# A change to a kernel

A Trainium2 kernel in raw Bass. Each change is traced through the code before it is run; then its result is given, and at the end why.

## The inputs

From the reference program:

~~~python
D_MODEL = 1024
BATCH = 1
SEQ = 256
DEPTH = 2
GRID_W = 64
CTX_LEN = 256
D_MIX = D_MODEL
CONF_W = D_MIX // 4
SCONV_W = D_MIX // 4
LRU_W = D_MIX // 2
MIX_HEAD_DIM = 64
MIX_HEADS = D_MIX // MIX_HEAD_DIM
CONF_K = 31
SCONV_K = 3
LRU_CONV_K = 4
CONF_PAD = ((CONF_K - 1) // 2, (CONF_K - 1) // 2)
SCONV_PAD = ((SCONV_K - 1) // 2, (SCONV_K - 1) // 2)
LRU_PAD = (LRU_CONV_K // 2, LRU_CONV_K - 1 - LRU_CONV_K // 2)
LRU_HEAD_DIM = 64
LRU_HEADS = LRU_W // LRU_HEAD_DIM
LRU_C = 8.0
D_FF = ((8 * D_MODEL // 3 + 127) // 128) * 128
N_EXPERTS = 8
TOP_K = 2
N_DENSE = (DEPTH + 1) // 2
N_MOE = DEPTH // 2
EPS = 1e-6
SPLITS = (CONF_W, 2 * CONF_W, 2 * CONF_W + SCONV_W, 2 * CONF_W + 2 * SCONV_W,
          2 * CONF_W + 3 * SCONV_W, 2 * CONF_W + 3 * SCONV_W + LRU_W)
W_IN_COLS = 2 * CONF_W + 3 * SCONV_W + 2 * LRU_W
C_X_START = SPLITS[4]
C_X_END = SPLITS[5]
kernel_name = 'hybrid_conformer_shortconv_rglru_moe_dit'
~~~

The reference program's inputs, by name, type and shape:

~~~text
x: float32 [1, 256, 1024]
c: float32 [1, 1024]
ctx: float32 [1, 256, 1024]
c_ctx: float32 [1024]
w_mod: float32 [2, 1024, 6144]
b_mod: float32 [2, 6144]
g_norm1: float32 [2, 1024]
g_norm2: float32 [2, 1024]
w_in: float32 [2, 1024, 2304]
conf_w: float32 [2, 31, 256]
conf_b: float32 [2, 256]
conf_ln_g: float32 [2, 256]
conf_ln_b: float32 [2, 256]
sconv_w: float32 [2, 3, 256]
lru_conv_w: float32 [2, 4, 512]
lru_conv_b: float32 [2, 512]
lru_wa: float32 [2, 2, 8, 64, 64]
lru_ba: float32 [2, 2, 512]
lru_wx: float32 [2, 2, 8, 64, 64]
lru_bx: float32 [2, 2, 512]
lru_lam: float32 [2, 2, 512]
g_mix: float32 [2, 1024]
w_out: float32 [2, 1024, 1024]
ffn_w1: float32 [1, 1024, 2816]
ffn_w3: float32 [1, 1024, 2816]
ffn_w2: float32 [1, 2816, 1024]
router_w: float32 [1, 1024, 8]
router_b: float32 [1, 8]
moe_w1: float32 [1, 8, 1024, 2816]
moe_w3: float32 [1, 8, 1024, 2816]
moe_w2: float32 [1, 8, 2816, 1024]
g_final: float32 [1024]
~~~

## The kernel

This version passes the check below. Parts that the changes do not touch are left out, as marked.

~~~python
import concourse.bass as bass
from concourse import mybir
from contextlib import ExitStack
F32 = mybir.dt.float32
F32R = mybir.dt.float32r
I32 = mybir.dt.int32
U32 = mybir.dt.uint32
ALU = mybir.AluOpType
ACT = mybir.ActivationFunctionType
AXX = mybir.AxisListType.X
P = 128
D = 1024
KD = D // P
NC = 256
NX = 256
T = NC + NX
GRID = 64
ROWS = NX // GRID
DFF = 2816
KF = DFF // P
KG = KF // 2
NE = 8
CAP = 128
MORE = 3
NT = 4
NS = NE - NT
TURNS = NE + MORE + 1
SCAP = 64
# ... lines 29 to 41 left out
SPL = 3
WIN_ORDER = [0, 1, 4, 3, 2, 5, 6, 7, 8]
NWIN, NWOUT = 9, 4
UP, DOWN = 2 * KF // 2, KF // 2
PER_EXPERT = UP + DOWN
# ... lines 47 to 53 left out
E_SLOT = [j % RING for j in range(PER_EXPERT)]
# ... lines 55 to 57 left out
assert len(UPC) == UP
PARTS = 6
W1_FIRST, W3_FIRST = (0, 8, 16), (4, 12, 19)
SILU_AT = {0: 3, 1: 3, 2: 11, 3: 11, 4: 18, 5: 19}
# ... lines 62 to 68 stand in the diff
X_DONE_AT = {0: 3, 1: 11, 2: 18}
X_W3_AT = {0: 7, 1: 15, 2: 21}
X_SILU_AT = {0: 2, 1: 9, 2: 16}
X_BEHIND = {j: (j + AHEAD,) if j + AHEAD < PER_EXPERT else () for j in range(PER_EXPERT)}
X_BEHIND.update({0: (), 1: (3,), 2: (4, 5)})
# ... lines 74 to 76 left out
X_BANK, TURN_BANK = 7, 6
# ... lines 78 to 143 left out
def program(nc, a, out, known, marks):
    def at(*name):
        return known[name] if known else 1
    ctx = ExitStack()
    with ctx:
# ... lines 149 to 151 left out
        def sb(name, shape, dt=F32):
            size = 4
            for s in shape[1:]:
                size *= s
            t = nc.alloc_sbuf_tensor_at(name, shape, dt, offset=cursor[0])
            cursor[0] += -(-size // 32) * 32
            return t
        ident = sb("ident", [P, P])
# ... lines 160 to 201 left out
        lm = sb("lm", [P, 4, T])
        cursor[0] = rest
        cursor[0] = rest
        f_hi = sb("f_hi", [P, KG, T], F32R)
# ... lines 206 to 213 stand in the diff
        gs = sb("gs", [P, 2, 512])
        hid = sb("hid", [P, 2, 512])
        hd_hi = sb("hd_hi", [P, KF, CAP], F32R)
        hd_lo = sb("hd_lo", [P, KF, CAP], F32R)
        y_hi = sb("y_hi", [P, D], F32R)
        y_lo = sb("y_lo", [P, D], F32R)
# ... lines 220 to 259 left out
        selTx = sb("selTx", [P, XGROUP, NX])
        assert cursor[0] <= nc.sbuf_usable_end, cursor[0]
        cursor[0] = gates_at
        before = sb("before", [P, P])
# ... lines 264 to 270 stand in the diff
        y_x = sb("y_x", [P, 256])
        assert cursor[0] <= gates_at + 16 * P * 4, cursor[0]
        cursor[0] = area
        hdx = sb("hdx", [P, 6, P])
        hcs = sb("hcs", [P, KD, SCAP])
        y_s = sb("y_s", [P, 512])
        sel_x, sel, sel_s = picks[:, :, 0:P], picks[:, :, P:2 * P], picks[:, :, 2 * P:3 * P]
        JOINT = slice(P - XCAP, 2 * P + SCAP)
        JW = XCAP + CAP + SCAP
        def gather_width(s):
            return CAP + SCAP if s else CAP
        def gathered(n, s):
            w = gather_width(s)
            return bank[GATHER_BANK[n % 3]][:, 0:2 * w].rearrange("p (k c) -> p k c", k=2)
# ... lines 285 to 290 left out
        bank = [ctx.enter_context(nc.psum_tensor(f"bank{i}", [P, 512], F32)) for i in range(8)]
        MOD, STAT = bank[6], bank[7]
        pe_done, act_done, dve_done, pool_done = sem("pe_done"), sem("act_done"), sem("dve_done"), sem("pool_done")
# ... lines 294 to 298 left out
        x_dve, x_act, x_pe = sem("x_dve"), sem("x_act"), sem("x_pe")
        s_dve, s_act, s_pe = sem("s_dve"), sem("s_act"), sem("s_pe")
# ... lines 301 to 346 left out
        pe_n, act_n, dve_n, pool_n = (Count(marks) for _ in range(4))
        fpe_n, fact_n, fdve_n = (Count(marks) for _ in range(3))
        xpe_n, xact_n, xdve_n = (Count(marks) for _ in range(3))
        spe_n, sact_n, sdve_n = (Count(marks) for _ in range(3))
# ... lines 351 to 390 left out
        def _(sp):
            def load(c):
# ... lines 393 to 396 left out
                if c[0] == "up":
                    dst = slot.rearrange("p (k w c) -> p k w c", k=KD, w=2)
                    f = P * (KG * c[1] + c[2])
                    for w, name in enumerate(("ffn_w1", "ffn_w3")):
                        src = a[name][0].rearrange("(k p) c -> p k c", p=P)[:, :, f:f + P]
                        sp.dma_start(dst[:, :, w, :], src).then_inc(raw_in[n % RAW], 16)
                else:
                    k = {"mod": 2, "down": KG}.get(c[0], KD)
                    dst = slot[:, 0:width(c)].rearrange("p (k c) -> p k c", k=k)
                    sp.dma_start(dst, weights(c)).then_inc(raw_in[n % RAW], 16)
            def gate_weights(l):
                for w, name in enumerate(("lru_wa", "lru_wx")):
                    for d in range(2):
                        src = a[name][l, d].rearrange("(t u) i j -> u i t j", u=2)
# ... lines 411 to 428 left out
            def expert_chunk(e, j, slot, landed):
                if j < UP:
                    m, k0, nk, c0, nc_ = UPC[j]
                    src = a[("moe_w1", "moe_w3")[m]][0].rearrange("e (k p) c -> (e k) p c", p=P)
                    src = src[bass.ds(e * KD + k0, nk), :, c0:c0 + nc_]
                    sp.dma_start(slot.rearrange("p (k c) -> p k c", k=nk), src.rearrange("k p c -> p k c"))\
                      .then_inc(landed[E_SLOT[j]], 16)
                else:
                    src = a["moe_w2"][0].rearrange("e (k p) c -> (e k) p c", p=P)
                    src = src[bass.ds(e * KF + 2 * (j - UP), 2), :, :]
# ... lines 439 to 441 left out
            last = {E_SLOT[j]: j for j in range(PER_EXPERT)}
# ... lines 443 to 601 left out
        def _(pe):
            def mm(dst, lhsT, rhs, first, last):
                return nc.tensor.matmul(dst, lhsT, rhs, start=first, stop=last)
# ... lines 605 to 644 left out
            def mean_square(l, w, ts, blocks):
                for d in blocks:
                    pe.wait_ge(act_done, at("sq", l, w, d))
                    for g in range(GROUPS):
                        tokens, cols = quarter(ts, g)
                        i = mm(STAT[32 * g:32 * g + 32, cols], ones_d[:, :].to_broadcast([P, 32]), sq[:, d % 2, tokens], d == 0, d == KD - 1)
                    i.then_inc(pe_done, pe_n("ms", l, w, d))
            def broadcast(dst, ts, done, count, *name):
                for g in range(GROUPS):
                    tokens, cols = quarter(ts, g)
# ... lines 655 to 712 left out
            def head_sums(l, ts, dst, blocks):
                for i8 in blocks:
                    pe.wait_ge(act_done, at("head_sq", l, i8))
                    for g in range(GROUPS):
                        tokens, cols = quarter(ts, g)
# ... lines 718 to 721 left out
            def head_factor(l, ts, i8):
                cols = head_cols(ts, i8 // 4)
# ... lines 724 to 730 left out
            for l in range(2):
# ... lines 732 to 751 left out
                for q in range(8):
# ... lines 753 to 776 left out
                    if q == 4:
                        pe.wait_ge(dve_done, at("conf_c", l, 1))
                        for v in range(2):
                            pe.wait_ge(act_done, at("conf_sq", l, v))
                            for g in range(GROUPS):
                                tokens, cols = quarter(ts, g)
# ... lines 783 to 825 left out
                def up_block(c, w, banks, k):
# ... lines 827 to 830 left out
                    if k == KD - 1:
                        i.then_inc(pe_done, pe_n("mm", ORD[c]))
                for g in range(2):
# ... lines 834 to 853 left out
                    for d in range(KD):
# ... lines 855 to 861 left out
                        i.then_inc(pe_done, pe_n("mm", ORD[c]))
# ... lines 863 to 871 left out
            i.then_inc(pe_done, pe_n("logit_rows"))
            def token_rows(t, half):
# ... lines 874 to 876 left out
                i.then_inc(pe_done, pe_n("ht", t, half))
# ... lines 878 to 882 left out
            i.then_inc(pe_done, pe_n("logits"))
# ... lines 884 to 888 left out
            i.then_inc(pe_done, pe_n("total"))
            token_rows(1, 1)
            mm(bank[7][:, RANK:RANK + NE], before[:, :], mask[:, 0, :], True, True)
            mm(bank[7][:, RANK + NE:RANK + 2 * NE], all1[:, :], mask[:, 0, :], True, False)
            i = mm(bank[7][:, RANK + NE:RANK + 2 * NE], before[:, :], mask[:, 1, :], False, True)
# ... lines 894 to 914 stand in the diff
                for d in blocks:
                    mm(dst(d), y_hi[:, P * d:P * d + P], selT[:, :], True, False)
                    i = mm(dst(d), y_lo[:, P * d:P * d + P], selT[:, :], False, not (x or s))
                if x:
                    for d in blocks:
                        i = mm(dst(d), y_x[:, P * (d % 2):P * (d % 2) + P], selTx[:, d // 2, :], False, not s)
                if s:
                    for d in blocks:
                        i = mm(dst(d), y_s[:, P * (d % 4):P * (d % 4) + P], selTs(d // 4), False, True)
                i.then_inc(done, count(*name))
            def x_mm(j):
                slot = raw[:, E_SLOT[j], :]
                pe.wait_ge(exp_in[E_SLOT[j]], e_arrived[j])
                if j < UP:
# ... lines 929 to 931 left out
                    if j in W1_FIRST[1:]:
                        pe.wait_ge(x_dve, at("x_hid", W1_FIRST.index(j) - 1))
# ... lines 934 to 941 left out
                else:
                    if j == UP:
                        pe.wait_ge(x_dve, at("x_hid", 2))
# ... lines 945 to 953 left out
            def turn_bank_free(j, de, ae, sd, sa, top, s):
# ... lines 955 to 959 left out
                if kind == "sel":
                    pe.wait_ge(act_done, at("e_selT") + ae)
                    pe.wait_ge(dve_done, at("e_slot_w") + de)
                elif kind == "t":
                    pe.wait_ge(dve_done, at("e_hd", n) + de)
                elif kind == "s_sel":
                    pe.wait_ge(s_dve, at("s_selT") + sd)
                elif kind == "s":
                    pe.wait_ge(s_act, at("s_hd", n) + sa)
                elif kind == "x_sel":
                    pe.wait_ge(x_dve, at("x_selT"))
                else:
                    pe.wait_ge(x_act, at("x_hd", n))
            def x_turn(n):
                pe.wait_ge(x_dve, at("x_hid", n))
                for t in range(2):
                    i = nc.tensor.transpose(bank[TURN_BANK][:, P * t:P * t + P], hidx[:, P * t:P * t + P], ident[:, :])
                i.then_inc(x_pe, xpe_n("x_turn", n))
            def s_turn(g, sd):
                pe.wait_ge(s_dve, at("s_hid", g) + sd)
                for t in range(4 if g < 2 else 3):
                    i = nc.tensor.transpose(bank[TURN_BANK][:, P * t:P * t + P], hid_s[:, P * t:P * t + P], ident[:, :])
# ... lines 982 to 990 stand in the diff
                slot = s_raw(j)
                if j == 0 and not first:
                    pe.wait_ge(s_act, at("s_y") - Ksa + sa)
                if j in W1_FIRST[1:]:
                    pe.wait_ge(s_act, at("s_silu", W1_FIRST.index(j) - 1) + sa)
                if j in W3_FIRST[1:]:
                    pe.wait_ge(s_dve, at("s_hid", W3_FIRST.index(j) - 1) + sd)
                if j == W3_FIRST[0]:
                    pe.wait_ge(dve_done, at("e_add", 1) + n * Kd)
# ... lines 1000 to 1020 left out
            def expert(turn_no, top=False, s=True):
                de, ae = turn_no * Kd, turn_no * Ka
                sd, sa = (turn_no * Ksd, turn_no * Ksa) if s else (0, 0)
                first, second = top, isinstance(turn_no, int) and turn_no == 1
                def turn(p):
                    pe.wait_ge(dve_done, at("e_hid", p) + de)
# ... lines 1027 to 1029 left out
                    i.then_inc(pe_done, pe_n("e_turn", p))
                def up(j):
                    m, k0, nk, c0, nc_ = UPC[j]
                    sl = j % SPL
                    if j in W1_FIRST[1:]:
                        pe.wait_ge(act_done, at("e_silu", 2 * W1_FIRST.index(j) - 1) + ae)
                    if j == W3_FIRST[0]:
                        pe.wait_ge(dve_done, at("e_add", KD - 1) + de)
                    elif j in W3_FIRST:
                        pe.wait_ge(dve_done, at("e_hid", 2 * W3_FIRST.index(j) - 1) + de)
                    if j < SPL and not s:
                        pe.wait_ge(m_dve, (turn_no - NT) * SPL + (j + 1))
                    elif j < SPL:
                        pe.wait_ge(dve_done, at("first_lo", j) if first else at("next_lo", j) - Kd + de)
                    else:
                        pe.wait_ge(dve_done, at("e_lo", j) + de)
                    for kk in range(nk):
                        for o in range(0, nc_, 512):
# ... lines 1048 to 1053 left out
                            if first and j == 1 and kk == 0:
                                i.then_inc(pe_done, pe_n("e_back", o // 512))
                    i.then_inc(pe_done, pe_n("e_mm", j))
                def down(j):
                    sl = j % SPL
                    if j == UP:
                        pe.wait_ge(dve_done, at("e_hid", PARTS - 1) + de)
                    pe.wait_ge(dve_done, at("e_lo", j) + de)
                    if (j - UP) % 2 == 0:
                        pe.wait_ge(dve_done, at("e_hd", (j - UP) // 2) + de)
                    for kk in range(2):
                        k = 2 * (j - UP) + kk
                        for half in range(2):
                            cols = slice(D * kk + 512 * half, D * kk + 512 * half + 512)
                            i = split_mm(bank[2 + half][:, :], (hd_hi[:, k, :], hd_lo[:, k, :]),
# ... lines 1069 to 1075 stand in the diff
                    if j < UP:
                        up(j)
                    else:
                        down(j)
                    if s:
                        s_mm(j, turn_no, first)
                    for x in X_BEHIND[j] if top else ():
                        x_mm(x)
                    if j == 0 and not first:
                        if second:
                            pe.wait_ge(x_act, at("x_y"))
                        pe.wait_ge(dve_done, at("e_y", 1) - Kd + de)
                        for odd in range(2):
                            back(range(odd, KD, 2), pe_done, pe_n, ("e_back", odd), x=second, s=s)
                    if j == SEL_AT:
                        pe.wait_ge(dve_done, at("e_add", 3) + de)
# ... lines 1092 to 1098 left out
                    for p in parts_at(TURN_AT, j):
                        turn_bank_free(j, de, ae, sd, sa, top, s)
                        turn(p)
                    for g in parts_at(S_TURN_AT, j) if s else ():
                        turn_bank_free(j, de, ae, sd, sa, top, s)
                        s_turn(g, sd)
                    for n in parts_at(X_TURN_AT, j) if top else ():
                        turn_bank_free(j, de, ae, sd, sa, top, s)
                        x_turn(n)
                    for n in GATHER_AT.get(j, ()):
                        if n == 0:
                            pe.wait_ge(dve_done, at("next_sel") + de)
                            if s:
# ... lines 1112 to 1136 stand in the diff
            marks[("per_expert", "pe")] = pe_n.n - n0
            marks[("per_s", "pe")] = spe_n.n - ns0
            pe_n.n, pe_n.again = n0, True
            spe_n.again = True
            expert(1)
            with pe.Fori(2, NT, 1) as e:
                expert(e)
            pe.wait_ge(s_dve, at("s_hc") + (NS - 1) * Ksd)
            pe.wait_ge(x_dve, at("again"))
            with pe.Fori(0, MORE, 1) as r:
                left = pe.value_load(again_i[0:1, 0, bass.ds(r, 1)], min_val=0, max_val=NE)
                with pe.If(left > 0):
# ... lines 1149 to 1155 stand in the diff
                for n, y_part in enumerate((y_hi, y_lo)):
                    mm(bank[d][:, 0:NX], y_part[:, P * d:P * d + P], selT[:, :], n == 0, False)
            for d in range(KD):
                mm(bank[d][:, 0:NX], y_s[:, P * (d % 4):P * (d % 4) + P], selTs(d // 4), False, True)\
                    .then_inc(fin_pe, fpe_n("last_back", d))
            for half in range(2):
                pe.wait_ge(fin_dve, at("last_add", 4 * half + 3))
                for t in range(2):
                    for d in range(4 * half, 4 * half + 4):
                        i = nc.tensor.transpose(bank[2 * half + t][:, P * (d % 4):P * (d % 4) + P],
                                                xT[:, d, NC + P * t:NC + P * t + P], ident[:, :])
                    i.then_inc(fin_pe, fpe_n("fin_turn", t, half))
        @block.scalar
        def _(act):
# ... lines 1170 to 1186 left out
            def root(l, w, ts):
                act.wait_ge(pe_done, at("ms", l, w, KD - 1))
                _, cols = quarter(ts, 0)
# ... lines 1190 to 1205 left out
            for n, (parts, _, _) in enumerate(TABLES):
                for name, row, rows in parts:
                    src = a[name]
# ... lines 1209 to 1221 left out
            for l in range(2):
# ... lines 1223 to 1243 left out
                for c in WIN_ORDER[2:]:
# ... lines 1245 to 1248 left out
                    for t in range(2):
                        last = ("evac", s) if t else ()
# ... lines 1251 to 1299 left out
                def head_root(part):
                    act.wait_ge(pe_done, at("head_ms", l, (1, KD - 1)[part]))
                    _, cols = quarter(ts, 0)
                    nc.scalar.activation(rs[:, head_cols(ts, part)], HEAD_SUM[part][:, cols], ACT.Sqrt, bias=eps[:, :])\
                        .then_inc(act_done, act_n("head_sd", l, part))
# ... lines 1305 to 1309 left out
                for d in range(2):
# ... lines 1311 to 1324 left out
                    if d == 0:
# ... lines 1326 to 1328 left out
                        _, cols = quarter(ts, 0)
# ... lines 1330 to 1359 left out
                for g in range(2):
# ... lines 1361 to 1373 left out
                    for d in range(KD):
                        if g == 1 and d:
                            squares(1, 1, slice(0, T), ("down", 1), [d - 1])
# ... lines 1377 to 1381 left out
            root_table(ACT.Exp)
            act.wait_ge(dve_done, at("gap"))
            nc.scalar.activation(pr[:, :, 1], pr[:, :, 0], ACT.Exp).then_inc(act_done, act_n("gap_exp"))
# ... lines 1385 to 1392 stand in the diff
                if name != "first_hi":
                    act.wait_ge(pe_done, at("e_mm", (j - SPL) % PER_EXPERT) + shift)
                nc.scalar.activation(w_hi[:, j % SPL, :], raw[:, E_SLOT[j], :], ACT.Copy)\
                    .then_inc(act_done, act_n(name, j))
            def x_step(j):
                for n in parts_at(X_SILU_AT, j):
                    if n:
                        act.wait_ge(x_dve, at("x_hid", n - 1))
                    act.wait_ge(x_pe, at("x_mm", X_DONE_AT[n]))
                    nc.scalar.activation(gsx[:, :], bank[X_BANK][:, 0:256], ACT.Silu).then_inc(x_act, xact_n("x_silu", n))
                for n in parts_at(X_TURN_AT, j - 1):
                    act.wait_ge(x_pe, at("x_turn", n))
                    nc.scalar.activation(hdx[:, 2 * n:2 * n + 2, :],
                                         bank[TURN_BANK][:, 0:256].rearrange("p (u c) -> p u c", u=2), ACT.Copy)\
                        .then_inc(x_act, xact_n("x_hd", n))
                if j == X_Y_AT:
                    act.wait_ge(x_dve, at("x_slot_w"))
# ... lines 1410 to 1412 left out
            def s_step(j, n):
                sp_, sd = n * at("per_s", "pe"), n * at("per_s", "dve")
                for g in parts_at(S_SILU_AT, j):
                    w = 512 if g < 2 else 384
                    act.wait_ge(s_pe, at("s_mm", S_DONE_AT[g]) + sp_)
                    if g:
                        act.wait_ge(s_dve, at("s_hid", g - 1) + sd)
                    nc.scalar.activation(gs_s[:, 0:w], bank[4][:, 0:w], ACT.Silu).then_inc(s_act, sact_n("s_silu", g))
                for g in parts_at(S_TURN_AT, j - 1):
                    act.wait_ge(s_pe, at("s_turn", g) + sp_)
                    if g < 2:
                        nc.scalar.activation(hds(4 * g, 4), bank[TURN_BANK][:, :].rearrange("p (d c) -> p d c", d=2),
                                             ACT.Copy).then_inc(s_act, sact_n("s_hd", g))
                    else:
                        nc.scalar.activation(hds(8, 2), bank[TURN_BANK][:, 0:256].rearrange("p (d c) -> p d c", d=1),
                                             ACT.Copy).then_inc(s_act, sact_n())
                        nc.scalar.activation(hds(10), bank[TURN_BANK][:, 256:384], ACT.Copy)\
                            .then_inc(s_act, sact_n("s_hd", g))
                if j == PER_EXPERT - 1:
                    act.wait_ge(s_pe, at("s_mm", j) + sp_)
                    act.wait_ge(s_dve, at("s_slot_w") + sd)
                    nc.scalar.activation(y_s[:, :], bank[4][:, :], ACT.Copy, scale=slot_ws[:, :])\
                        .then_inc(s_act, sact_n("s_y"))
            def expert(turn_no, top=False, s=True, last=False):
                pp, de = turn_no * Kp, turn_no * Kd
                if not s:
                    for j in range(SPL):
                        act.wait_ge(exp_in[E_SLOT[j]], e_arrived[j] + turn_no * e_level[E_SLOT[j]])
                        act.wait_ge(pe_done, at("e_mm", PER_EXPERT - SPL + j) - Kp + pp)
                        nc.scalar.activation(w_hi[:, j, :], raw[:, E_SLOT[j], :], ACT.Copy).then_inc(m_act, 1)
                act.wait_ge(act_done, at("table") - Ka + turn_no * Ka)
# ... lines 1444 to 1450 left out
                for j in range(PER_EXPERT):
                    n = j + SPL
                    act.wait_ge(pe_done, at("e_mm", j) + pp)
                    if j == PER_EXPERT - 1:
                        act.wait_ge(dve_done, at("e_slot_w") + de)
# ... lines 1456 to 1466 left out
                    if j == SEL_AT:
                        act.wait_ge(pe_done, at("e_turned") + pp)
                        nc.scalar.activation(selT[:, :], bank[TURN_BANK][:, 0:NX], ACT.Copy)\
# ... lines 1470 to 1472 left out
                    for p in parts_at(SILU_AT, j):
                        if p >= 2:
                            act.wait_ge(dve_done, at("e_hid", p - 2) + de)
                        nc.scalar.activation(gs[:, p % 2, 0:part_cols(p)], bank[p % 2][:, 0:part_cols(p)], ACT.Silu)\
                            .then_inc(act_done, act_n("e_silu", p))
                    if top:
# ... lines 1479 to 1501 stand in the diff
            marks[("per_expert", "act")] = act_n.n - n0
            marks[("per_s", "act")] = sact_n.n - ns0
            act_n.n, act_n.again = n0, True
            sact_n.again = True
            with act.Fori(1, NT - 1, 1) as e:
                expert(e)
            expert(NT - 1, last=True)
            act.wait_ge(x_dve, at("again"))
            with act.Fori(0, MORE, 1) as r:
                left = act.value_load(again_i[0:1, 0, bass.ds(r, 1)], min_val=0, max_val=NE)
                with act.If(left > 0):
                    expert(r + NT, s=False)
# ... lines 1514 to 1526 left out
        def _(dve):
# ... lines 1528 to 1530 left out
            def low(s):
# ... lines 1532 to 1535 left out
                V.tensor_tensor(w_lo[:, s % SPL, 0:n], raw[:, POS[SPLIT[s]] % RAW, 0:n],
                                w_hi[:, s % SPL, 0:n].bitcast(F32), ALU.subtract).then_inc(dve_done, dve_n("lo", s))
            def inverse_rms(l, w):
                ts = slice(lo[l] if w == 2 else 0, T)
                dve.wait_ge(act_done, at("sd", l, w))
                _, cols = quarter(ts, 0)
                V.reciprocal(rs[:, cols], rs[:, cols]).then_inc(dve_done, dve_n("r", l, w))
            def normed(l, w, which, low_part):
                def t_of(d):
# ... lines 1545 to 1548 left out
                    for s in which:
                        i = V.scalar_tensor_tensor(tb[:, d % 2, tok(s)], xT[:, d, tok(s)], amp[:, l, w - 1, d, s:s + 1],
                                                   STAT[:, tok(s)], ALU.mult, ALU.mult)
                        i.then_inc(dve_done, dve_n(*(("t", l, w, d) if s == which[-1] else ())))
                def lo_of(d):
                    dve.wait_ge(act_done, at("h_hi", l, w, d))
                    for s in which:
# ... lines 1556 to 1558 left out
                        i.then_inc(dve_done, dve_n(*(("h_lo", l, w, d) if s == which[-1] else ())))
# ... lines 1560 to 1641 left out
            for l in range(2):
# ... lines 1643 to 1666 left out
                def gated(t):
# ... lines 1668 to 1672 left out
                    if l == 0:
                        last = NC // GRID - 1
# ... lines 1675 to 1692 left out
                def head_inverse(part):
                    cols = head_cols(ts, part)
# ... lines 1695 to 1710 left out
                conf_taps(budget["half"])
# ... lines 1712 to 1764 left out
                for d in range(2):
# ... lines 1766 to 1796 left out
                    for t in range(4):
# ... lines 1798 to 1800 left out
                        if d == 0:
                            V.tensor_tensor_scan(y[:, 4 + t, :], la[:, t, :], li[:, t, :], 0.0, ALU.mult, ALU.add)\
                                .then_inc(dve_done, dve_n("scan", l, 0, t))
                            if t == 2:
                                dve.wait_ge(act_done, at("conf_sd", l))
                                _, cols = quarter(ts, 0)
# ... lines 1807 to 1935 left out
            Kp, Ka, Kd = (at("per_expert", x) for x in ("pe", "act", "dve"))
# ... lines 1937 to 1991 left out
            def full_experts():
                V.tensor_tensor(key[:, :], skey[:, :], thr[:, :], ALU.subtract).then_inc(x_dve, xdve_n())
                x_own()
                V.scalar_tensor_tensor(full[:, :], key[:, :], 0.0, rev[:, :], ALU.is_gt, ALU.mult)\
                    .then_inc(x_dve, xdve_n())
                x_own()
                V.max(again[:, 0, :], full[:, :]).then_inc(x_dve, xdve_n())
                x_own()
                V.tensor_scalar(again[:, 1, :], again[:, 0, :], -1.0, float(NE), ALU.mult, ALU.add)\
                    .then_inc(x_dve, xdve_n())
                x_own()
                V.tensor_scalar(again[:, 1, :], again[:, 1, :], float(NE - 1), None, ALU.min).then_inc(x_dve, xdve_n())
                x_own()
                V.tensor_copy(again_i[:, :, :], again[:, :, :]).then_inc(x_dve, xdve_n())
                x_own()
                V.tensor_scalar(order_t[:, NE:TURNS], iota_s[:, NE:TURNS], 0.0, None, ALU.add).then_inc(x_dve, xdve_n())
                x_own()
                V.tensor_copy(col_i[:, NT:NE], order_t[:, NE:TURNS]).then_inc(x_dve, xdve_n())
            def more_turns():
                for r in range(MORE + 1):
                    at_r = dve.value_load(again_i[0:1, 1, r:r + 1], min_val=0, max_val=NE - 1)
                    V.tensor_copy(order_t[:, r:r + 1], order_f[:, bass.ds(at_r, 1)]).then_inc(x_dve, xdve_n())
                    V.tensor_copy(full[:, r:r + 1], cap[:, bass.ds(at_r, 1)]).then_inc(x_dve, xdve_n())
                x_own()
                V.tensor_copy(order_i[:, NT:NE], order_t[:, 0:MORE + 1]).then_inc(x_dve, xdve_n("again"))
            def more_columns():
                x_own()
                for r in range(MORE + 1):
                    e = dve.value_load(order_i[0:1, NT + r:NT + r + 1], min_val=0, max_val=NE - 1)
                    for t in range(2):
                        V.tensor_tensor(pos[:, t, NE + r:NE + r + 1], pos[:, t, bass.ds(e, 1)], full[:, r:r + 1],
                                        ALU.subtract).then_inc(x_dve, xdve_n())
                    V.tensor_copy(comb[:, :, NE + r:NE + r + 1], comb[:, :, bass.ds(e, 1)]).then_inc(x_dve, xdve_n())
            def expert(turn_no, top=False, s=True, last=False):
                pp, ae, de = turn_no * Kp, turn_no * Ka, turn_no * Kd
                if not s:
                    for j in range(SPL):
                        dve.wait_ge(m_act, (turn_no - NT) * SPL + (j + 1))
                        V.tensor_tensor(w_lo[:, j, :], raw[:, E_SLOT[j], :], w_hi[:, j, :].bitcast(F32), ALU.subtract)\
                            .then_inc(m_dve, 1)
                def hd_low(p):
                    n = part_cols(p) // P
                    dve.wait_ge(act_done, at("e_hd_hi", p) + ae)
# ... lines 2035 to 2038 left out
                for j in range(PER_EXPERT):
                    n = j + SPL
                    dve.wait_ge(pe_done, at("e_mm", j) + pp)
                    if j == PER_EXPERT - 1:
                        for half in range(2):
                            cols = slice(512 * half, 512 * half + 512)
                            dve.wait_ge(act_done, at("e_y_hi", half) + ae)
# ... lines 2046 to 2055 left out
                    if j == SEL_AT + 1:
                        dve.wait_ge(dve_done, at("e_end") - Kd + de)
                        dve.wait_ge(act_done, at("e_selT") + ae)
                        V.tensor_copy(slot_w[:, :], bank[TURN_BANK][:, 256:257]).then_inc(dve_done, dve_n("e_slot_w"))
                    for p in parts_at(HID_AT, j):
                        w = part_cols(p)
                        dve.wait_ge(act_done, at("e_silu", p) + ae)
# ... lines 2063 to 2068 left out
                    if s:
                        s_step(j, turn_no)
                    for p in parts_at(TURN_AT, j - 2):
                        hd_low(p)
                    if n < PER_EXPERT:
                        e_low(n, ae, "e_hi", "e_lo")
                    elif s and not last:
                        e_low(n - PER_EXPERT, ae, "next_hi", "next_lo")
# ... lines 2077 to 2092 stand in the diff
                        pick(turn_no + 1, "next_sel", de)
                dve.wait_ge(dve_done, dve_n.n + de)
                V.memset(slot_w[:, :], 0.0).then_inc(dve_done, dve_n("e_end"))
            def s_pick(turn, shift, name):
                c = dve.value_load(col_i[0:1, bass.ds(turn, 1)], min_val=0, max_val=TURNS - 1)
                column = bass.ds(c, 1)
                V.tensor_copy(pos1_s[:, :, :], pos[:, :, column]).then_inc(s_dve, sdve_n())
                V.tensor_copy(cw1_s[:, :, :], comb[:, :, column]).then_inc(s_dve, sdve_n())
                dve.wait_ge(s_dve, sdve_n.n + shift)
                for t in range(2):
                    V.tensor_scalar(sel_s[:, t, :], iota_ss[:, :], pos1_s[:, t, :], None, ALU.is_equal)\
                        .then_inc(s_dve, sdve_n(*((name,) if t else ())))
# ... lines 2105 to 2111 left out
            V.tensor_copy(pos1_s[:, :, :], pos[:, :, column_s]).then_inc(s_dve, sdve_n())
# ... lines 2113 to 2116 left out
            for t in range(2):
                V.tensor_scalar(sel_x[:, t, :], iota_x[:, :], pos1[:, t, :], None, ALU.is_equal)\
                    .then_inc(x_dve, xdve_n(*(("x_sel",) if t else ())))
            dve.wait_ge(s_dve, sdve_n.n)
            for t in range(2):
                V.tensor_scalar(sel_s[:, t, :], iota_ss[:, :], pos1_s[:, t, :], None, ALU.is_equal)\
                    .then_inc(s_dve, sdve_n(*(("s_first_sel",) if t else ())))
# ... lines 2124 to 2126 left out
            own()
            for t in range(2):
                V.scalar_tensor_tensor(comb[:, t, 0:NE], oh[:, 1, t, :], pr[:, t, 3:4], comb[:, t, 0:NE],
                                       ALU.mult, ALU.add).then_inc(dve_done, dve_n())
# ... lines 2131 to 2161 stand in the diff
            expert(0, top=True)
            K = dve_n.n - n0
            marks[("per_expert", "dve")] = K
            marks[("per_s", "dve")] = sdve_n.n - ns0
            dve_n.n, dve_n.again = n0, True
            sdve_n.n, sdve_n.again = ns0, True
            x_own()
            with dve.Fori(1, NT - 1, 1) as e:
                expert(e)
            dve_n.n, sdve_n.n = n0, ns0
            expert(NT - 1, last=True)
            dve.wait_ge(dve_done, n0 + NT * K)
# ... lines 2174 to 2179 left out
            for d in range(KD):
                dve.wait_ge(fin_pe, at("last_back", d))
                V.scalar_tensor_tensor(xT[:, d, NC:T], bank[d][:, 0:NX], modT[:, 1, 40 + d, 1:2], xT[:, d, NC:T],
                                       ALU.mult, ALU.add).then_inc(fin_dve, fdve_n("last_add", d))
# ... lines 2184 to 2189 left out
            for t in range(2):
# ... lines 2191 to 2193 left out
                for half in range(2):
                    cols = slice(512 * half, 512 * half + 512)
# ... lines 2196 to 2219 left out
~~~

## The check

Each version is built for the chip and then run in the instruction-level simulator with its race detector on. The run must end, and the outputs must be finite and agree with the reference within bounds. A version can fail by a data race, a semaphore race, a deadlock, NaN or inf, wrong values, a read of memory that it has not written, or a refusal by the build. The simulator fills memory that was never written with NaN and refuses most reads of bytes that still belong to an earlier tile.

## Change 1, to the kernel above

~~~diff
--- before.py
+++ after.py
@@ -62,7 +62,8 @@
 HID_AT = {0: 7, 1: 7, 2: 15, 3: 15, 4: 20, 5: 21}
 TURN_AT = {0: 9, 1: 11, 2: 17, 3: 19, 4: 23, 5: 25}
 SEL_AT, PICK_AT = 5, 14
-GATHER_AT = {23: (0, 1, 2), 26: (3, 4, 5), 29: (6, 7)}
+GATHERS = KD // 2
+GATHER_AT = {23: (0, 1, 2), 26: (3,)}
 GATHER_BANK = (0, 1, 5)
 XCAP = 32
 XGROUP = P // XCAP
@@ -206,8 +207,7 @@
         f_lo = sb("f_lo", [P, KG, T], F32R)
         cursor[0] = area
         hT = sb("hT", [P, KD, NX])
-        ht_hi = sb("ht_hi", [P, 2, D], F32R)
-        ht_lo = sb("ht_lo", [P, 2, D], F32R)
+        ht = sb("ht", [P, 2, D])
         selT = sb("selT", [P, NX], F32R)
         hc_hi = sb("hc_hi", [P, KD, CAP], F32R)
         hc_lo = sb("hc_lo", [P, KD, CAP], F32R)
@@ -264,7 +264,7 @@
         all1 = sb("all1", [P, P])
         iota_s = sb("iota_s", [P, CAP])
         iota_x = sb("iota_x", [P, P])
-        picks = sb("picks", [P, 2, 3 * P], F32R)
+        picks = sb("picks", [P, 2, 3 * P])
         hcx = sb("hcx", [P, KD, XCAP])
         lgT = nc.alloc_sbuf_tensor_at("lgT", [P, NX], F32, offset=cursor[0])
         gsx = sb("gsx", [P, 256])
@@ -894,21 +894,20 @@
             i.then_inc(pe_done, pe_n("rank"))
             Kd, Ka = at("per_expert", "dve"), at("per_expert", "act")
             def gather(n, s):
-                part, w = n // 4, gather_width(s)
+                w = gather_width(s)
                 for kk in range(2):
-                    k = 2 * (n % 4) + kk
+                    k = 2 * n + kk
                     for t in range(2):
-                        i = mm(bank[GATHER_BANK[n % 3]][:, w * kk:w * kk + w], (ht_hi, ht_lo)[part][:, t, P * k:P * k + P],
+                        i = mm(bank[GATHER_BANK[n % 3]][:, w * kk:w * kk + w], ht[:, t, P * k:P * k + P],
                                picks[:, t, P:P + w], t == 0, t == 1)
                 i.then_inc(pe_done, pe_n("next_gather", n))
-            def first_gather(part, b):
-                src = (ht_hi, ht_lo)[part]
+            def first_gather():
                 for k in range(KD):
                     for t in range(2):
-                        i = mm(bank[b + k // 2][:, JW * (k % 2):JW * (k % 2) + JW], src[:, t, P * k:P * k + P],
+                        i = mm(bank[4 + k // 2][:, JW * (k % 2):JW * (k % 2) + JW], ht[:, t, P * k:P * k + P],
                                picks[:, t, JOINT], t == 0, t == 1)
                     if k % 2:
-                        i.then_inc(pe_done, pe_n("first_gather", part, k // 2))
+                        i.then_inc(pe_done, pe_n("first_gather", k // 2))
             def back(blocks, done, count, name, x=False, s=False):
                 def dst(d):
                     return bank[BACK[d // 2]][:, 256 * (d % 2):256 * (d % 2) + 256]
@@ -982,9 +981,9 @@
                 i.then_inc(s_pe, spe_n("s_turn", g))
             def turned_sel(which, weight, done, count, name):
                 for t in range(2):
-                    mm(bank[TURN_BANK][:, 256:257], which[:, t, :].bitcast(F32), weight[:, t, :], t == 0, t == 1)
+                    mm(bank[TURN_BANK][:, 256:257], which[:, t, :], weight[:, t, :], t == 0, t == 1)
                 for t in range(2):
-                    i = nc.tensor.transpose(bank[TURN_BANK][:, P * t:P * t + P], which[:, t, :].bitcast(F32), ident[:, :])
+                    i = nc.tensor.transpose(bank[TURN_BANK][:, P * t:P * t + P], which[:, t, :], ident[:, :])
                 i.then_inc(done, count(name))
             def s_mm(j, n, first):
                 sd, sa = n * Ksd, n * Ksa
@@ -1069,7 +1068,7 @@
                                          (w_hi[:, sl, cols], w_lo[:, sl, cols]), k == 0, k == KF - 1)
                     i.then_inc(pe_done, pe_n("e_mm", j))
                 if not first:
-                    pe.wait_ge(act_done, at("next_hc", 7) - Ka + ae)
+                    pe.wait_ge(dve_done, at("next_hc_lo", GATHERS - 1) - Kd + de)
                     if s:
                         pe.wait_ge(s_dve, at("s_hc") - Ksd + sd)
                 for j in range(PER_EXPERT):
@@ -1112,25 +1111,23 @@
                                 pe.wait_ge(s_dve, at("s_sel") + sd)
                                 pe.wait_ge(s_dve, at("s_hid", 2) + sd)
                         if n >= 3:
-                            pe.wait_ge(act_done, at("next_hc", n - 3) + ae)
+                            pe.wait_ge(dve_done, at("next_hc_lo", n - 3) + de)
                             if s:
                                 pe.wait_ge(s_dve, at("s_part", n - 3) + sd)
                         gather(n, s)
                 if not s:
                     pe.wait_ge(dve_done, at("e_y", 1) + de)
-                    pe.wait_ge(act_done, at("next_hc", 7) + ae)
+                    pe.wait_ge(dve_done, at("next_hc_lo", GATHERS - 1) + de)
             pe.wait_ge(dve_done, at("first_sel"))
             pe.wait_ge(x_dve, at("x_sel"))
             pe.wait_ge(s_dve, at("s_first_sel"))
-            pe.wait_ge(act_done, at("ht_hi", 1, 1))
-            first_gather(0, 4)
-            pe.wait_ge(dve_done, at("ht_lo"))
-            first_gather(1, 0)
+            pe.wait_ge(act_done, at("ht_sb", 1, 1))
+            first_gather()
             Ksd, Ksa = at("per_s", "dve"), at("per_s", "act")
             pe.wait_ge(x_dve, at("x_hc"))
             for j in range(AHEAD):
                 x_mm(j)
-            pe.wait_ge(act_done, at("first_hc", 1, 3))
+            pe.wait_ge(dve_done, at("first_hc_lo", GATHERS - 1))
             pe.wait_ge(s_dve, at("s_first_hc"))
             n0, ns0 = pe_n.n, spe_n.n
             expert(0, top=True)
@@ -1149,7 +1146,7 @@
                     expert(r + NT, s=False)
                 pe.nop()
             pe.wait_ge(dve_done, at("e_y", 1) + (NT - 1) * Kd)
-            pe.wait_ge(act_done, at("next_hc", 7) + (NT - 1) * Ka)
+            pe.wait_ge(dve_done, at("next_hc_lo", GATHERS - 1) + (NT - 1) * Kd)
             for d in (0, 1, 2, 3, 5, 6, 7, 4):
                 if d == 4:
                     pe.wait_ge(s_act, at("s_y") + (NS - 1) * Ksa)
@@ -1385,8 +1382,8 @@
             for t in range(2):
                 for half in range(2):
                     act.wait_ge(pe_done, at("ht", t, half))
-                    nc.scalar.activation(ht_hi[:, t, 512 * half:512 * half + 512], bank[2 * t + half][:, :], ACT.Copy)\
-                        .then_inc(act_done, act_n("ht_hi", t, half))
+                    nc.scalar.activation(ht[:, t, 512 * half:512 * half + 512], bank[2 * t + half][:, :], ACT.Copy)\
+                        .then_inc(act_done, act_n("ht_sb", t, half))
             Kp, Kd, Ka = (at("per_expert", x) for x in ("pe", "dve", "act"))
             def e_hi(j, shift, level, name):
                 act.wait_ge(exp_in[E_SLOT[j]], e_arrived[j] + level)
@@ -1479,23 +1476,16 @@
                         x_step(j)
                     for n in GATHER_AT.get(j - 1, ()):
                         act.wait_ge(pe_done, at("next_gather", n) + pp)
-                        k = 2 * (n % 4)
-                        nc.scalar.activation((hc_hi, hc_lo)[n // 4][:, k:k + 2, :], gathered(n, s)[:, :, 0:CAP], ACT.Copy)\
+                        nc.scalar.activation(hc_hi[:, 2 * n:2 * n + 2, :], gathered(n, s)[:, :, 0:CAP], ACT.Copy)\
                             .then_inc(act_done, act_n("next_hc", n))
                     if s:
                         s_step(j, turn_no)
-            def first_gathered(part, b):
-                for n in range(4):
-                    act.wait_ge(pe_done, at("first_gather", part, n))
-                    if part:
-                        act.wait_ge(s_dve, at("s_first_hc", n) if n < 3 else at("s_first_hc"))
-                    nc.scalar.activation((hc_hi, hc_lo)[part][:, 2 * n:2 * n + 2, :],
-                                         bank[b + n][:, 0:2 * JW].rearrange("p (k c) -> p k c", k=2)[:, :, XCAP:XCAP + CAP],
-                                         ACT.Copy).then_inc(act_done, act_n("first_hc", part, n))
-            first_gathered(0, 4)
-            e_hi(0, 0, 0, "first_hi")
-            first_gathered(1, 0)
-            for j in range(1, SPL):
+            for n in range(GATHERS):
+                act.wait_ge(pe_done, at("first_gather", n))
+                nc.scalar.activation(hc_hi[:, 2 * n:2 * n + 2, :],
+                                     bank[4 + n][:, 0:2 * JW].rearrange("p (k c) -> p k c", k=2)[:, :, XCAP:XCAP + CAP],
+                                     ACT.Copy).then_inc(act_done, act_n("first_hc", n))
+            for j in range(SPL):
                 e_hi(j, 0, 0, "first_hi")
             n0, ns0 = act_n.n, sact_n.n
             expert(0, top=True)
@@ -2077,16 +2067,14 @@
                     else:
                         V.memset(nil[:, n - PER_EXPERT:n - PER_EXPERT + 1], 0.0)\
                             .then_inc(dve_done, dve_n("next_lo", n - PER_EXPERT))
-                    for n in GATHER_AT.get(j - 1, ()) if s else ():
+                    for n in GATHER_AT.get(j - 1, ()):
+                        two = slice(2 * n, 2 * n + 2)
                         dve.wait_ge(act_done, at("next_hc", n) + ae)
-                        dst = hcs[:, 2 * (n % 4):2 * (n % 4) + 2, :]
-                        src = gathered(n, s)[:, :, CAP:CAP + SCAP]
-                        if n < 4:
-                            i = V.tensor_copy(dst, src)
-                        else:
-                            dve.wait_ge(s_dve, at("s_part", n - 4) + turn_no * at("per_s", "dve"))
-                            i = V.tensor_tensor(dst, src, dst, ALU.add)
-                        i.then_inc(s_dve, sdve_n(*(("s_part", n) if n < 7 else ("s_hc",))))
+                        V.tensor_tensor(hc_lo[:, two, :], gathered(n, s)[:, :, 0:CAP], hc_hi[:, two, :].bitcast(F32),
+                                        ALU.subtract).then_inc(dve_done, dve_n("next_hc_lo", n))
+                        if s:
+                            V.tensor_copy(hcs[:, two, :], gathered(n, s)[:, :, CAP:CAP + SCAP])\
+                                .then_inc(s_dve, sdve_n(*(("s_part", n) if n < GATHERS - 1 else ("s_hc",))))
                     if top and j in MORE_AT:
                         (full_experts, more_turns, more_columns)[MORE_AT.index(j)]()
                     if j == PICK_AT:
@@ -2131,31 +2119,15 @@
             own()
             V.tensor_copy(cw1[:, :, :], comb[:, :, column]).then_inc(dve_done, dve_n("first_cw"))
             V.tensor_copy(cw1_s[:, :, :], comb[:, :, column_s]).then_inc(s_dve, sdve_n("s_first_cw"))
-            for t in range(2):
-                for half in range(2):
-                    cols = slice(512 * half, 512 * half + 512)
-                    dve.wait_ge(act_done, at("ht_hi", t, half))
-                    V.tensor_tensor(ht_lo[:, t, cols], bank[2 * t + half][:, :], ht_hi[:, t, cols].bitcast(F32),
-                                    ALU.subtract).then_inc(dve_done, dve_n(*(("ht_lo",) if t and half else ())))
-            def first_gathered(part, b):
-                for n in range(4):
-                    if part == 0:
-                        dve.wait_ge(act_done, at("first_hc", part, n))
-                    else:
-                        dve.wait_ge(pe_done, at("first_gather", part, n))
-                    src = bank[b + n][:, 0:2 * JW].rearrange("p (k c) -> p k c", k=2)
-                    for dst, cols, done, count, name in (
-                            (hcx[:, 2 * n:2 * n + 2, :], slice(0, XCAP), x_dve, xdve_n, "x_hc"),
-                            (hcs[:, 2 * n:2 * n + 2, :], slice(XCAP + CAP, JW), s_dve, sdve_n, "s_first_hc")):
-                        if part == 0:
-                            i = V.tensor_copy(dst, src[:, :, cols])
-                        else:
-                            i = V.tensor_tensor(dst, src[:, :, cols], dst, ALU.add)
-                        i.then_inc(done, count(*((name, n) if part and n < 3 else (name,) if part else ())))
-            first_gathered(0, 4)
-            dve.wait_ge(x_dve, xdve_n.n)
-            dve.wait_ge(s_dve, sdve_n.n)
-            first_gathered(1, 0)
+            for n in range(GATHERS):
+                src = bank[4 + n][:, 0:2 * JW].rearrange("p (k c) -> p k c", k=2)
+                two, last = slice(2 * n, 2 * n + 2), n == GATHERS - 1
+                dve.wait_ge(act_done, at("first_hc", n))
+                V.tensor_copy(hcx[:, two, :], src[:, :, 0:XCAP]).then_inc(x_dve, xdve_n(*(("x_hc",) if last else ())))
+                V.tensor_copy(hcs[:, two, :], src[:, :, XCAP + CAP:JW])\
+                    .then_inc(s_dve, sdve_n(*(("s_first_hc",) if last else ())))
+                V.tensor_tensor(hc_lo[:, two, :], src[:, :, XCAP:XCAP + CAP], hc_hi[:, two, :].bitcast(F32), ALU.subtract)\
+                    .then_inc(dve_done, dve_n("first_hc_lo", n))
             for j in range(SPL):
                 e_low(j, 0, "first_hi", "first_lo")
             n0, ns0 = dve_n.n, sdve_n.n
~~~

### Trace

1. Hunks in order.
   - `GATHERS = 4` and `GATHER_AT = {23: (0, 1, 2), 26: (3,)}`: four gathers instead of eight, still in banks 0, 1, 5, with n = 3 again in bank 0.
   - `ht_hi`/`ht_lo` become one F32 `ht`; `picks` becomes F32.
   - PE `gather` and `first_gather`: one pass; `first_gather` writes banks 4 to 7 only, with marks `("first_gather", k // 2)`.
   - `turned_sel`: the bitcasts go.
   - PE waits move from `next_hc` 7 (act_done) to `next_hc_lo` 3 (dve_done), and from `first_hc` 1,3 to `first_hc_lo` 3.
   - ACT: `ht_sb` copies; `next_hc` writes `hc_hi` only; `first_hc` n = 0..3 reads banks 4..7; `first_hi` follows for all j.
   - DVE: `next_hc_lo` subtract and one `hcs` copy per n; the `ht_lo` block and two-part `first_gathered` are replaced by one loop over banks 4..7, writing `hcx`, `hcs`, `hc_lo`.

2. Space and aliases. `ht` is 2*1024*4 = 8192 bytes against 16384 before, so the area shrinks. From `area`, `hdx` takes 6*128*4 = 3072, `hcs` 8*64*4 = 2048 and `y_s` 2048, together 7168 bytes, inside the 8192 bytes of `hT`. Do DVE's early `hcs` writes overwrite live `ht`? `hcs` ends at 5120, below 8192, so they do not. `token_rows`, the transpose source user of `hT`, precedes `first_gather` on PE, and DVE reaches `hcs` only through `first_hc`, hence through `first_gather`.

3. Operands. The gather multiplies F32 `ht` by F32 `picks`, a matched pair. Width: `w = 192` with s, two blocks 384 columns; `JW = 32 + 128 + 64 = 224`, two blocks 448 columns, under the 512 of one bank. `picks` columns 96..319 are `JOINT`; `src[:, :, 0:32]` is x, 32:160 the main slots, 160:224 s. The new subtract reads one PSUM input and one SBUF input, and writes F32R to SBUF. That keeps within the Trainium skill's PSUM page, where VectorE may take one tensor input from PSUM.

4. Arithmetic. `hc_hi` is the F32R copy of the bank, `hc_lo` is bank minus `hc_hi`. Each selected column is one token row times 1, so this gives the same split as the old gathers of high and low parts. `hcs` and `hcx` now take the whole value in one copy. The values are right if the reads see the gather's data.

5. Rows `ht`. ACT writes `ht` from banks 0 to 3 and increments `ht_sb`; PE waits `at("ht_sb", 1, 1)` before `first_gather()`. ACT copies are strict FIFO and each increments at completion, so the last count covers all four quarters. The removed `ht_lo` reads of banks 0..3 leave only ACT reads there, covered by the same wait.

6. Steady gathers. At j = 23 PE issues n = 0, 1, 2. At ACT's j = 24 each is copied to `hc_hi` after `next_gather`. DVE at j = 24 waits `next_hc`, subtracts, then copies `hcs` with mark `("s_part", n)`. At j = 26, n = 3 waits `next_hc_lo` 0 and `s_part` 0: both readers of bank 0 besides ACT, whose copy precedes the subtract. Does that deadlock? DVE's j = 24 needs `e_mm` 24 only, issued before PE's j = 26. It closes. `up` ends at chunk 21 and both `hc` writes come after `e_mm` 24, so the old operands are no longer read.

7. Turn boundary. PE waits `next_hc_lo` 3 minus `Kd` plus `de`, and `s_hc` when s. For n = 3 the `hcs` copy follows the subtract; `s_hc` covers it. Before the MORE turns the printed wait on `s_hc` plus `(NS - 1) * Ksd` does so too. With `s=False` the DVE loop still performs the subtract, since its `if s else ()` has gone, so `Kd` stays uniform; gather width becomes 128 in all three engines through `gathered(n, s)`. No miscount.

8. First gather, early trips. n = 0: PE fills bank 4, ACT copies cols 32:160, DVE waits `first_hc` 0, then reads bank 4 three times: `hcx`, `hcs`, `hc_lo`. A middle trip, n = 2, does the same in bank 6. The dropped `dve.wait_ge(x_dve, xdve_n.n)` and its s twin guarded read-modify-write adds into `hcx` and `hcs`; those adds are gone and nothing needs the waits.

9. Last trip, n = 3: `src = bank[7]`, columns 0:448. The order of instructions is:
   `V.tensor_copy(hcx[:, two, :], src[:, :, 0:XCAP]).then_inc(x_dve, ... "x_hc")`, then the `hcs` copy (`s_first_hc`), then the `hc_lo` subtract (`first_hc_lo` 3).
   So `x_hc` is reached while two reads of bank 7 are still to come. Who waits on `x_hc`? PE: `pe.wait_ge(x_dve, at("x_hc"))`, then `for j in range(AHEAD): x_mm(j)`. Only after these come the waits on `first_hc_lo` and `s_first_hc`.

10. Where does `x_mm` write? `X_BANK, TURN_BANK = 7, 6`, and ACT's `x_silu` reads `bank[X_BANK][:, 0:256]` after `x_mm` of chunk 3. `X_BEHIND` gives chunk 3 at j = 1 and 4, 5 at j = 2, so chunks 0, 1, 2 are issued ahead and accumulate in bank 7. `x_mm(0)` therefore writes columns of bank 7 that DVE still reads: `hcs` takes columns 160:224 and 384:448, `hc_lo` takes 32:160 and 256:384. Columns 32:224 overlap directly, and the whole bank is shared on the same quadrants anyway.

11. Can another wait order them? In `x_mm` the printed ones are `exp_in[E_SLOT[j]]`, a weight DMA, and `x_dve` on `x_hid` for later W1 chunks and at `j == UP`, which do not apply at j = 0. Lines 929 to 931 and 934 to 941 are left out; they are unchanged. A wait there on `first_hc_lo` is impossible since that name is new, and one on `s_first_hc` would still leave the subtract. The old order was safe because the adds from banks 0..3 that raised `x_hc` came after every part 0 read of banks 4..7. The Trainium skill's PSUM page says that a TensorE write and a VectorE read of one bank and quadrant together raise a collision, with wrong data for the reader; here they also touch the same bytes.

12. Remaining places. `turned_sel` without bitcast reads F32 directly. ACT's `hc_hi` copy of bank 7 precedes `x_hc`, since DVE waits `first_hc` 3. `expert(0)` enters only after `first_hc_lo` 3 and `s_first_hc`, so banks 4, 5, 6 are free by then. Only bank 7 is exposed.

13. Weighing. The build has nothing to object to in the printed operands, and no wait cycle appears. The first fault met is `x_mm(0)` writing bank 7 against DVE's last `hcs` copy and `hc_lo` subtract, unordered on every schedule; wrong `hc_lo` or `hcs` values would only follow from it. With the race detector on, the expected report is a data race in PSUM bank 7.

Verdict before the run: it fails with a data race (chance of passing: 5 in 100).

### Result

The version failed with a data race.

~~~text
PsumBankConflict: PSUM bank conflict (core 0): PE WRITE(bank7) and the earlier DVE READ(bank7) both use PSUM bank 7, partitions 0-31, and nothing orders them: the earlier instruction is DVE instruction #751 and engine PE is only synchronized with DVE instructions through #749.
Prior Instruction I-13643 : DVE TensorTensor out=[dt.float32r@hc_lo_94_set+768:[[1024, 128], [1, 256]]] in=[dt.float32@bank7_set+32:[[512, 128], [224, 2], [1, 128]], dt.float32@hc_hi_93_set+768:[[1024, 128], [1, 256]]] op=AluOpType.subtract  update:S[dve_done]++1
Current Instruction I-6480 :  PE Matmult wait:S[exp_in0]>=16 out=[dt.float32@bank7_set:[[512, 32], [1, 256]]] in=[dt.float32@raw_64_set:[[10240, 128], [1, 256]], dt.float32@hcx_147_set:[[256, 128], [1, 32]]] start_tensor_calc=True stop_tensor_calc=False tile_size=(128, 32) tile_position=(0, 0) 
~~~

## Trying a fix

Steps 9 to 11 found it: DVE #749 raises `x_hc`, while #751, the subtract into `hc_lo`, still reads `bank7`, which `x_mm(0)` writes. PE must await `first_hc_lo` 3 and `s_first_hc` before the `AHEAD` loop. Moving both waits up covers the #750 copy too; the steady gathers already wait so.

~~~diff
--- before.py
+++ after.py
@@ -1126,8 +1126,8 @@
             Ksd, Ksa = at("per_s", "dve"), at("per_s", "act")
             pe.wait_ge(x_dve, at("x_hc"))
+            pe.wait_ge(dve_done, at("first_hc_lo", GATHERS - 1))
+            pe.wait_ge(s_dve, at("s_first_hc"))
             for j in range(AHEAD):
                 x_mm(j)
-            pe.wait_ge(dve_done, at("first_hc_lo", GATHERS - 1))
-            pe.wait_ge(s_dve, at("s_first_hc"))
             n0, ns0 = pe_n.n, spe_n.n
             expert(0, top=True)
~~~

All three DVE reads of bank 7 now complete before `x_mm(0)`, and ACT's copy does through `first_hc` 3. The awaited DVE work needs only `first_gather`, issued earlier, so no cycle forms, and no count or size changes. The remaining risk is a hidden fault: the change also dropped DVE waits on `x_dve` and `s_dve`, which left-out lines may have leaned on. A pass is likelier than not. Chance of passing: 77 in 100.

The patched version passed the check.

The pass confirms, in the simulator and not on a chip, that the moved waits close the race. They cure it: both reads of bank 7 that follow the `hcx` copy now precede `x_mm(0)`. Their overlap with the `AHEAD` chunks is given up. Raising `x_hc` last in the DVE loop would also serve. The forecast's "needs only `first_gather`" is false: `dve.wait_ge(act_done, at("first_hc", n))` needs ACT's copy too. The fix also says that PE must await `s_first_hc` before the `AHEAD` loop; for bank 7 the wait on `first_hc_lo` 3 is enough, since DVE issues the subtract that raises it after the `hcs` copy of the same trip.

## Why change 1 failed

Two engines that use one PSUM bank and quadrant must be ordered; the rule stands in the message and in the Trainium skill's PSUM page. That page says a collision raises an error and mostly gives the reader wrong data, so a run on a chip would go wrong whenever the two accesses overlap in time. Before the change the part 1 adds raised `x_hc`, after every part 0 read of banks 4 to 7.

The trace in hindsight. Steps 9 to 11 decided it, and they hold. Step 7 has one slip: PE takes its gather width from `gather_width(s)` directly, and only ACT and DVE take it through `gathered(n, s)`; the width is the same. Step 6 has another: it says that DVE's j = 24 needs `e_mm` 24 only, but the subtract also waits for ACT's `next_hc`, which waits for `next_gather`. PE issues the gathers n = 0 to 2 at j = 23, before the wait at j = 26, so these waits close no cycle. Step 10 took chunks 0 to 2 as issued ahead; the printed `X_BEHIND` gives chunk 3 at j = 1, which fits `AHEAD` = 3. Step 11 rested partly on left-out lines of `x_mm`; the message, with PE synchronized only through #749, settles that they hold no saving wait. The pass of the patched version supports steps 6 and 7 on the later gathers, step 8 on the dropped waits and step 12 on `turned_sel`, in the simulator; no run tested those hunks alone.

To carry over. When a change moves or merges the uses of PSUM banks (here a two-pass gather made one pass), check for each semaphore raised among them (here `x_hc`) whether later uses of the same bank still follow it, and which banks its waiter uses next before any further wait.
